# Reordering of the attention prologue: delayed first V-weight load, statistics broadcast, first modulation block, transpose copies and filler matmuls

A Trainium2 kernel in Tile, reviewed for correctness before it was run.

## The reference

~~~python
import jax, jax.numpy as jnp
from jax import lax
import numpy as np
D_MODEL = 1024
BATCH = 1
SEQ = 128
DEPTH = 2
DEC_BATCH = 1
DEC_SEQ = 256
PAST_LEN = 128
GRID_W = 64
N_MIXERS = 2
N_ATTN_LAYERS = (DEPTH + 1) // 2
N_GMLP_LAYERS = DEPTH // 2
N_HEADS = 16
HEAD_DIM = D_MODEL // N_HEADS
NA_ROWS = 8
NA_COLS = 16
Q_BLOCK = 128
CHUNK = 128
GMLP_WIDTH = 2 * D_MODEL
GMLP_GROUPS = 16
GMLP_GROUP_DIM = GMLP_WIDTH // GMLP_GROUPS
FFN_DIM = 2816
CONV_W = 3
EPS = 1e-6
kernel_name = 'hybrid_natten_gmlp_diffusion_step'
def rmsnorm(x, g):
    xf = x.astype(jnp.float32)
    y = xf * lax.rsqrt(jnp.mean(xf * xf, axis=-1, keepdims=True) + EPS)
    return (y * g.astype(jnp.float32)).astype(x.dtype)
def layernorm(x, g):
    xf = x.astype(jnp.float32)
    xc = xf - jnp.mean(xf, axis=-1, keepdims=True)
    y = xc * lax.rsqrt(jnp.mean(xc * xc, axis=-1, keepdims=True) + EPS)
    return (y * g.astype(jnp.float32)).astype(x.dtype)
def adaln(cond, w_ada, b_ada):
    mod = jax.nn.silu(cond) @ w_ada + b_ada
    return jnp.split(mod[:, None, :], 6, axis=-1)
def modulate(h, shift, scale):
    return h * (1 + scale) + shift
def qkv_proj(h, w_qkv):
    B, T, _ = h.shape
    qkv = (h @ w_qkv).reshape(B, T, 3, N_HEADS, HEAD_DIM)
    qkv = jnp.transpose(qkv, (2, 0, 3, 1, 4))
    return qkv[0], qkv[1], qkv[2]
def merge_heads(o):
    B, H, T, Dh = o.shape
    return jnp.transpose(o, (0, 2, 1, 3)).reshape(B, T, H * Dh)
def context_attention(q, k, v):
    B, H, S, Dh = q.shape
    nb = S // Q_BLOCK
    scale = HEAD_DIM ** -0.5
    qb = jnp.moveaxis(q.reshape(B, H, nb, Q_BLOCK, Dh), 2, 0)
    def block(qi):
        s = jnp.einsum('bhqd,bhkd->bhqk', qi, k).astype(jnp.float32) * scale
        p = jax.nn.softmax(s, axis=-1).astype(v.dtype)
        return jnp.einsum('bhqk,bhkd->bhqd', p, v)
    o = lax.map(block, qb)
    return jnp.moveaxis(o, 0, 2).reshape(B, H, S, Dh)
def neighbourhood_attention(q, k, v, k_ctx, v_ctx, rpb):
    B, H, T, Dh = q.shape
    rows = T // GRID_W
    kh = min(NA_ROWS, rows)
    n_win = kh * NA_COLS
    scale = HEAD_DIM ** -0.5
    qg = q.reshape(B, H, rows, GRID_W, Dh)
    kg = k.reshape(B, H, rows, GRID_W, Dh)
    vg = v.reshape(B, H, rows, GRID_W, Dh)
    r_idx = jnp.arange(rows)
    row_start = jnp.clip(r_idx - kh // 2, 0, rows - kh)
    cols = jnp.arange(GRID_W)
    col_start = jnp.clip(cols - NA_COLS // 2, 0, GRID_W - NA_COLS)
    col_idx = col_start[:, None] + jnp.arange(NA_COLS)[None, :]
    col_off = col_idx - cols[:, None] + (NA_COLS - 1)
    def row_block(args):
        q_r, r, rs = args
        k_blk = lax.dynamic_slice_in_dim(kg, rs, kh, axis=2)
        v_blk = lax.dynamic_slice_in_dim(vg, rs, kh, axis=2)
        k_win = k_blk[:, :, :, col_idx, :]
        v_win = v_blk[:, :, :, col_idx, :]
        row_off = rs + jnp.arange(kh) - r + (NA_ROWS - 1)
        bias = jnp.transpose(rpb[:, row_off][:, :, col_off], (0, 2, 1, 3))
        s_win = (jnp.einsum('bhqd,bhiqjd->bhqij', q_r, k_win).astype(jnp.float32) * scale
                 + bias.astype(jnp.float32)).reshape(B, H, GRID_W, n_win)
        s_ctx = jnp.einsum('bhqd,bhcd->bhqc', q_r, k_ctx).astype(jnp.float32) * scale
        p = jax.nn.softmax(jnp.concatenate([s_win, s_ctx], axis=-1), axis=-1).astype(v.dtype)
        p_win = p[..., :n_win].reshape(B, H, GRID_W, kh, NA_COLS)
        p_ctx = p[..., n_win:]
        return (jnp.einsum('bhqij,bhiqjd->bhqd', p_win, v_win)
                + jnp.einsum('bhqc,bhcd->bhqd', p_ctx, v_ctx))
    o = lax.map(row_block, (jnp.moveaxis(qg, 2, 0), r_idx, row_start))
    return jnp.moveaxis(o, 0, 2).reshape(B, H, T, Dh)
def chunk_gmlp(h, w_in, g_v, w_s, b_s, w_out):
    B, T, _ = h.shape
    nc = T // CHUNK
    z = jax.nn.gelu(h @ w_in)
    u, vv = jnp.split(z, 2, axis=-1)
    vv = layernorm(vv, g_v).reshape(B, nc, CHUNK, GMLP_GROUPS, GMLP_GROUP_DIM)
    mixed = jnp.einsum('gpq,bnqgc->bnpgc', w_s, vv) + jnp.transpose(b_s)[:, :, None]
    return (u * mixed.reshape(B, T, GMLP_WIDTH)) @ w_out
def conv_ffn(h, w_up, w_conv, b_conv, w_down):
    T = h.shape[1]
    a = h @ w_up
    pad = CONV_W // 2
    ap = jnp.pad(a, ((0, 0), (pad, pad), (0, 0)))
    a = sum(ap[:, j:j + T] * w_conv[j] for j in range(CONV_W)) + b_conv
    g, val = jnp.split(a, 2, axis=-1)
    return (jax.nn.silu(g) * val) @ w_down
def setup_inputs(seed: int = 0) -> dict:
    key = jax.random.key(seed)
    ks = jax.random.split(key, 24)
    D, E, F, G = D_MODEL, GMLP_WIDTH, FFN_DIM, GMLP_GROUPS
    nrm = jax.random.normal
    return {
        'x_prompt': nrm(ks[0], (BATCH, SEQ, D), jnp.float32),
        'x_sample': nrm(ks[1], (DEC_BATCH, DEC_SEQ, D), jnp.float32),
        'cache_k': nrm(ks[2], (DEC_BATCH, N_ATTN_LAYERS, N_HEADS, PAST_LEN, HEAD_DIM), jnp.float32),
        'cache_v': nrm(ks[3], (DEC_BATCH, N_ATTN_LAYERS, N_HEADS, PAST_LEN, HEAD_DIM), jnp.float32),
        'c': nrm(ks[4], (DEC_BATCH, D), jnp.float32),
        'c_ctx': nrm(ks[5], (D,), jnp.float32),
        'w_ada': nrm(ks[6], (DEPTH, D, 6 * D), jnp.float32) * D ** -0.5,
        'b_ada': nrm(ks[7], (DEPTH, 6 * D), jnp.float32) * 0.01,
        'norm_mix_g': 1.0 + 0.02 * nrm(ks[8], (DEPTH, D), jnp.float32),
        'norm_ffn_g': 1.0 + 0.02 * nrm(ks[9], (DEPTH, D), jnp.float32),
        'norm_final_g': 1.0 + 0.02 * nrm(ks[10], (D,), jnp.float32),
        'w_qkv': nrm(ks[11], (N_ATTN_LAYERS, D, 3 * D), jnp.float32) * D ** -0.5,
        'w_attn_out': nrm(ks[12], (N_ATTN_LAYERS, D, D), jnp.float32) * D ** -0.5,
        'rpb': 0.2 * nrm(ks[13], (N_ATTN_LAYERS, N_HEADS, 2 * NA_ROWS - 1, 2 * NA_COLS - 1), jnp.float32),
        'w_gmlp_in': nrm(ks[14], (N_GMLP_LAYERS, D, 2 * E), jnp.float32) * D ** -0.5,
        'g_gmlp_v': 1.0 + 0.02 * nrm(ks[15], (N_GMLP_LAYERS, E), jnp.float32),
        'w_spatial': nrm(ks[16], (N_GMLP_LAYERS, G, CHUNK, CHUNK), jnp.float32) * CHUNK ** -0.5,
        'b_spatial': 1.0 + 0.01 * nrm(ks[17], (N_GMLP_LAYERS, G, CHUNK), jnp.float32),
        'w_gmlp_out': nrm(ks[18], (N_GMLP_LAYERS, E, D), jnp.float32) * E ** -0.5,
        'w_ffn_up': nrm(ks[19], (DEPTH, D, 2 * F), jnp.float32) * D ** -0.5,
        'w_ffn_conv': nrm(ks[20], (DEPTH, CONV_W, 2 * F), jnp.float32) * CONV_W ** -0.5,
        'b_ffn_conv': 0.01 * nrm(ks[21], (DEPTH, 2 * F), jnp.float32),
        'w_ffn_down': nrm(ks[22], (DEPTH, F, D), jnp.float32) * F ** -0.5,
    }
def reference(x_prompt, x_sample, cache_k, cache_v, c, c_ctx, w_ada, b_ada, norm_mix_g,
              norm_ffn_g, norm_final_g, w_qkv, w_attn_out, rpb, w_gmlp_in, g_gmlp_v,
              w_spatial, b_spatial, w_gmlp_out, w_ffn_up, w_ffn_conv, b_ffn_conv, w_ffn_down):
    x = x_prompt
    ks_new, vs_new = [], []
    for l in range(DEPTH):
        sm, cm, gm, sf, cf, gf = adaln(c_ctx[None, :], w_ada[l], b_ada[l])
        h = modulate(rmsnorm(x, norm_mix_g[l]), sm, cm)
        j = l // N_MIXERS
        if l % N_MIXERS == 0:
            q, k, v = qkv_proj(h, w_qkv[j])
            mix = merge_heads(context_attention(q, k, v)) @ w_attn_out[j]
            ks_new.append(k)
            vs_new.append(v)
        else:
            mix = chunk_gmlp(h, w_gmlp_in[j], g_gmlp_v[j], w_spatial[j], b_spatial[j], w_gmlp_out[j])
        x = x + gm * mix
        h = modulate(rmsnorm(x, norm_ffn_g[l]), sf, cf)
        x = x + gf * conv_ffn(h, w_ffn_up[l], w_ffn_conv[l], b_ffn_conv[l], w_ffn_down[l])
    y_prompt = rmsnorm(x, norm_final_g)
    state_k = jnp.stack(ks_new, axis=1)
    state_v = jnp.stack(vs_new, axis=1)
    x = x_sample
    for l in range(DEPTH):
        sm, cm, gm, sf, cf, gf = adaln(c, w_ada[l], b_ada[l])
        h = modulate(rmsnorm(x, norm_mix_g[l]), sm, cm)
        j = l // N_MIXERS
        if l % N_MIXERS == 0:
            q, k, v = qkv_proj(h, w_qkv[j])
            o = neighbourhood_attention(q, k, v, cache_k[:, j], cache_v[:, j], rpb[j])
            mix = merge_heads(o) @ w_attn_out[j]
        else:
            mix = chunk_gmlp(h, w_gmlp_in[j], g_gmlp_v[j], w_spatial[j], b_spatial[j], w_gmlp_out[j])
        x = x + gm * mix
        h = modulate(rmsnorm(x, norm_ffn_g[l]), sf, cf)
        x = x + gf * conv_ffn(h, w_ffn_up[l], w_ffn_conv[l], b_ffn_conv[l], w_ffn_down[l])
    y_sample = rmsnorm(x, norm_final_g)
    return (y_prompt, y_sample, state_k, state_v)
_drawn_inputs = setup_inputs
def setup_inputs(seed=0):
    import zlib
    import numpy as np
    out = dict(_drawn_inputs(seed))
    spreads = {}
    factors = {'norm_mix_g': 3.261,
     'norm_ffn_g': 2.982,
     'norm_final_g': 24.02,
     'rpb': 22.872,
     'g_gmlp_v': 186.898,
     'b_spatial': 200.0,
     'b_ffn_conv': 7.213,
     'cache_k': 8.0,
     'cache_v': 8.0}
    for name, (base, spread) in spreads.items():
        noise = np.random.default_rng([zlib.crc32(name.encode()), seed]).standard_normal(out[name].shape)
        drawn = base * np.exp(spread * noise) if base else spread * noise
        out[name] = __import__('jax').numpy.asarray(drawn.astype(out[name].dtype))
    for name, factor in factors.items():
        out[name] = (out[name] * factor).astype(out[name].dtype)
    return out
~~~

## The kernel before

This version passed the check below.

Parts that the change does not touch are left out, as marked.

~~~python
from contextlib import ExitStack
import concourse.bass as bass
import concourse.tile as tile
from concourse import mybir
from concourse.masks import make_identity
from concourse._compat import with_exitstack
F32 = mybir.dt.float32
F32R = mybir.dt.float32r
BF16 = mybir.dt.bfloat16
AF = mybir.ActivationFunctionType
ALU = mybir.AluOpType
AX = mybir.AxisListType
P = 128
D = 1024
KD = D // P
NPR = 128
NSA = 256
NT = NPR + NSA
GROUPS = ((0, 0, NPR), (1, NPR, NT))
HD = 64
NPAIR = 8
E2 = 2048
NG = 16
FF = 2816
KF = FF // P
EPS = 1e-6
FAR = 1e30
SM, CM, GM, SF, CF, GF = range(6)
O_MIXG, O_FFNG, O_FIN, O_GV, O_CW, O_CB = 0, 16, 32, 40, 56, 320
NPRM = 408
ADA_BUFS = 2
@with_exitstack
def backbone(ctx: ExitStack, tc: tile.TileContext, x_in, cond_in, condr_in, b_ada_in, prm_in,
# ... lines 34 to 36 left out
    PSUM = bass.MemoryType.PSUM
    cst = ctx.enter_context(tc.tile_pool(name="cst", bufs=1))
    stg = ctx.enter_context(tc.tile_pool(name="stg", bufs=3))
    whp = ctx.enter_context(tc.tile_pool(name="whp", bufs=5))
    wlp = ctx.enter_context(tc.tile_pool(name="wlp", bufs=5))
    adp = ctx.enter_context(tc.tile_pool(name="adp", bufs=ADA_BUFS))
    hp = ctx.enter_context(tc.tile_pool(name="hp", bufs=1))
    tmp = ctx.enter_context(tc.tile_pool(name="tmp", bufs=1))
    ps_mm = ctx.enter_context(tc.tile_pool(name="ps_mm", bufs=3, space=PSUM))
    ps_sc = ctx.enter_context(tc.tile_pool(name="ps_sc", bufs=2, space=PSUM))
    ps_ta = ctx.enter_context(tc.tile_pool(name="ps_ta", bufs=1, space=PSUM))
    ps_tb = ctx.enter_context(tc.tile_pool(name="ps_tb", bufs=1, space=PSUM))
    ps_ad = ctx.enter_context(tc.tile_pool(name="ps_ad", bufs=1, space=PSUM))
    def bank(pool):
        return pool.tile([P, 512], F32, name="bank", tag="bank")
# ... lines 52 to 54 left out
    xs = [wlp.tile([P, D], F32R, name="lo", tag="lo").bitcast(F32) for _ in range(3)]
    for b in range(3):
        (nc.sync, nc.scalar)[b % 2].dma_start(xs[b], x_in[b])
    x = [cst.tile([P, NT], F32, name=f"x{k}") for k in range(KD)]
    cond = cst.tile([P, KD, 2], F32, name="cond")
    nc.gpsimd.dma_start(cond, cond_in)
    b_ada = cst.tile([P, 2, 48], F32, name="b_ada")
    nc.gpsimd.dma_start(b_ada, b_ada_in)
    prm = cst.tile([P, NPRM], F32, name="prm")
    nc.gpsimd.dma_start(prm, prm_in)
    zero = cst.tile([P, 1], F32, name="zero")
    nc.vector.memset(zero, 0.0)
    nc.scalar.activation(zero, zero, AF.Silu)
    fill = cst.tile([P, 512], BF16, name="fill")
    nc.vector.memset(fill, 1.0)
    cond_s = cst.tile([P, KD, 32], F32, name="cond_s")
    nc.vector.memset(cond_s, 0.0)
    ident = cst.tile([P, P], F32, name="ident")
    make_identity(nc, ident)
    ones = cst.tile([P, P], F32, name="ones")
    nc.vector.memset(ones, 1.0)
    mhalf = cst.tile([P, 4], F32, name="mhalf")
# ... lines 77 to 79 left out
    def load(src, ahead=0):
        a, b = src.shape[1], src.shape[2]
        n = a * b
        st = stg.tile([P, 1024], F32, name="st", tag="st")
        hi = whp.tile([P, 1024], F32R, name="hi", tag="hi")
        nc.sync.dma_start(st[:, :n].rearrange("p (a b) -> p a b", b=b), src)
        lo = wlp.tile([P, 1024], F32R, name="lo", tag="lo")
# ... lines 87 to 98 left out
    mods = [cst.tile([P, 6, KD, 2], F32, name=f"mod{l}") for l in range(2)]
# ... lines 100 to 106 left out
    def ada_tile(ring):
        tag = ("adw", "adb")[ring % 2]
        return adp.tile([P, D], F32, name=tag, tag=tag)
# ... lines 110 to 118 left out
    def ada_products(w):
# ... lines 120 to 127 left out
        sb = tmp.tile([P, 256], F32, name="ada_sb", tag="ada_sb")
        nc.scalar.copy(sb[:, :P], pa[:, :P])
        return sb
    def ada_turned(f, sb, tp):
        nc.tensor.transpose(tp[:, :P], sb[:, :P], ident)
        t = tp[:, :P].rearrange("p (h q r) -> p h q r", h=2, r=32)
        m = mods[0][:, 0:2, f]
# ... lines 135 to 139 left out
    class Ada:
        def __init__(self):
            order = [(0, SF), (0, CF)]
            self.todo = [(l, pc, k) for l, pc in order for k in range(KD)]
            self.ready = []
            self.pa = self.done = None
        def load(self, n):
            for _ in range(n):
                if len(self.ready) == ADA_BUFS or not self.todo:
                    return
                l, pc, k = self.todo.pop(0)
                t = ada_tile(0)
                nc.sync.dma_start(t, w_ada[k * P:(k + 1) * P, (pc - GM) * D:(pc - GM + 1) * D])
                self.ready.append((l, pc, k, t))
        def run(self, n):
            for _ in range(n):
                self.one(*self.ready.pop(0))
        def one(self, l, pc, k, t):
            if k == 0:
                self.pa = bank(ps_ad)
            for j in range(4):
                nc.tensor.matmul(self.pa[32 * j:32 * j + 32, 0:256], cond_s[:, k, :],
                                 t[:, 256 * j:256 * j + 256], start=(k == 0),
                                 stop=(k == KD - 1), tile_position=(0, 32 * j))
            if k == KD - 1:
                sb = tmp.tile([P, 256], F32, name="ada_sb", tag="ada_sb")
                nc.scalar.copy(sb, self.pa[:, 0:256])
                self.done = (l, pc, sb)
        def flush(self):
            if self.done is None:
                return
            l, pc, sb = self.done
            self.done = None
            tp = bank(ps_tb)
            for b in range(2):
                nc.tensor.transpose(tp[:, b * P:(b + 1) * P], sb[:, b * P:(b + 1) * P], ident)
            m = mods[l][:, pc]
            nc.vector.tensor_tensor(
                m.rearrange("p (j b) c -> p j b c", b=2),
                tp[:, 0:256].rearrange("p (b j r) -> p j b r", b=2, r=32)[:, :, :, 0:2],
                b_ada[:, l, pc * 8:pc * 8 + 8].rearrange("p (j b) -> p j b", b=2)
                .unsqueeze(3).to_broadcast([P, 4, 2, 2]), ALU.add)
            if pc == CF:
                gain(l, pc, slice(0, KD))
    ada = Ada()
    class AdaV:
        def __init__(self):
            self.cs = self.junk = None
            def both(l, p, q):
                return [(l, pc, k) for k in range(KD) for pc in (p, q)]
            def one(l, p):
                return [(l, p, k) for k in range(KD)]
            self.todo = (one(0, GM) + both(1, SM, CM)[:8]
                         + [t for k in range(KD) for t in ((0, GF, k), both(1, SM, CM)[8 + k])]
                         + one(1, GM) + both(1, SF, CF) + one(1, GF))
        def start(self, pool):
            self.cs = [pool.tile([P, D], F32, name=f"cs{c}") for c in range(2)]
            for c in range(2):
                nc.sync.dma_start(self.cs[c], condr_in[c:c + 1, :].partition_broadcast(P))
        def silu(self):
            for c in range(2):
                nc.scalar.activation(self.cs[c], self.cs[c], AF.Silu)
        def load(self, ring):
            l, pc, k = self.todo.pop(0)
            t = ada_tile(ring)
            nc.sync.dma_start(t, w_adaT[l, pc, k])
            return l, pc, k, t
        def half(self, c, l, pc, k, t):
            m = mods[l][:, pc, k]
            tc.keep_in_program_order(nc.vector.tensor_tensor_reduce(
                self.junk, t, self.cs[c], 1.0, 0.0, ALU.mult, ALU.add, m[:, c:c + 1]))
            if c:
                nc.vector.tensor_scalar(m, m, b_ada[:, l, pc * 8 + k:pc * 8 + k + 1], None, ALU.add)
                if pc in (CM, CF):
                    gain(l, pc, slice(k, k + 1))
        def run(self, n):
            for _ in range(n):
                block = self.load(len(self.todo))
                for c in range(2):
                    self.half(c, *block)
    ada_v = AdaV()
    def mod(l, pc, k, c):
        return mods[l][:, pc, k, c:c + 1]
    sq = {}
    def square(k, tag="t384", apart=True):
        sq["last"] = None
        if k == 0:
            sq["acc"] = tmp.tile([P, NT], F32, name="sqacc", tag="sqacc")
            nc.scalar.activation(sq["acc"], x[k], AF.Square)
            return
        t = tmp.tile([P, NT], F32, name="t384", tag=tag, bufs=2 if tag == "t384" else 1)
        nc.scalar.activation(t, x[k], AF.Square)
        if k < KD - 1 or not apart:
            nc.vector.tensor_tensor(sq["acc"], sq["acc"], t, ALU.add)
        else:
            sq["last"] = t
    def sums(pin=False, between=None):
        ss = bank(ps_tb)
        srcs = [src for src in (sq["acc"], sq["last"]) if src is not None]
        for i, src in enumerate(srcs):
            if i and between is not None:
                between()
            for b in range(3):
                mm = nc.tensor.matmul(ss[:, 2 * b:2 * b + 2], src[:, b * P:(b + 1) * P], ones[:, 0:2],
                                 start=(i == 0 and b == 0), stop=(i == len(srcs) - 1 and b == 2))
                if pin:
                    tc.keep_in_program_order(mm)
        return ss
    def inverse(ss):
        v = tmp.tile([P, 4], F32, name="rv", tag="rv", bufs=2)
        return rsqrt(ss[:, 0:6].rearrange("p (b c) -> p b c", c=2)[:, :, 0], v[:, 0:3], 1.0 / D)
    def rms():
        return spread(inverse(sums()))
    def spread(r):
        R = bank(ps_tb)
        for b in range(3):
            mm = nc.tensor.matmul(R[:, b * P:(b + 1) * P], r[:, b:b + 1].to_broadcast([P, P]), ident,
                                  start=True, stop=True)
        return R
    def rsqrt(src, v, scale):
        n = v.shape[1]
        nc.vector.tensor_scalar(v, src, scale, EPS, ALU.mult, ALU.add)
        y = tmp.tile([P, 4], F32, name="ry", tag="ry", bufs=2)[:, :n]
        nc.gpsimd.tensor_tensor(y, v, mhalf[:, :n], ALU.pow)
        t = tmp.tile([P, 4], F32, name="rt", tag="rt", bufs=2)[:, :n]
        nc.vector.tensor_tensor(t, y, y, ALU.mult)
        nc.vector.scalar_tensor_tensor(t, t, -0.5, v, ALU.mult, ALU.mult)
        r = tmp.tile([P, 4], F32, name="rr", tag="rr", bufs=2)[:, :n]
        nc.vector.scalar_tensor_tensor(r, t, 1.5, y, ALU.add, ALU.mult)
        return r
    hhi = hp.tile([P, KD, NT + 2], F32R, name="hhi")
    hlo = hp.tile([P, KD, NT + 2], F32R, name="hlo")
    def modulated(l, shift, scale, k, R):
        u = tmp.tile([P, NT], F32, name="t384", tag="t384", bufs=2)
        for c, a, b in GROUPS:
            nc.vector.scalar_tensor_tensor(u[:, a:b], x[k][:, a:b], mod(l, scale, k, c),
                                           R[:, a:b], ALU.mult, ALU.mult)
            nc.scalar.activation(hhi[:, k, a:b], u[:, a:b], AF.Identity,
                                 bias=mod(l, shift, k, c))
            nc.vector.scalar_tensor_tensor(hlo[:, k, a:b], u[:, a:b], mod(l, shift, k, c),
                                           hhi[:, k, a:b].bitcast(F32),
                                           ALU.add, ALU.subtract)
    def early(nxt, k):
        l, shift, scale = nxt
        split(hhi[:, k, NT:], hlo[:, k, NT:], mods[l][:, shift, k])
        for c, a, b in GROUPS:
            g = mod(l, scale, k, c)
            nc.scalar.activation(hhi[:, k, a:b], x[k][:, a:b], AF.Copy, scale=g)
            nc.vector.scalar_tensor_tensor(hlo[:, k, a:b], x[k][:, a:b], g,
                                           hhi[:, k, a:b].bitcast(F32), ALU.mult, ALU.subtract)
    def norm_first(nxt, units):
        w = [load(u) for u in units]
        Rp = rms()
        R = tmp.tile([P, 512], F32, name="R0", tag="R0")[:, :NT]
        nc.scalar.copy(R, Rp[:, :NT])
        ps = [bank(q) for q in (ps_mm, ps_mm, ps_sc, ps_ta)[:len(w)]]
        for k in range(KD):
            for wi, p in zip(w, ps):
                mac(p[:, :NT + 2], wsel(wi, k, slice(0, P)), h(k, slice(0, NT + 2)),
                    k == 0, k == KD - 1)
        for k in range(KD):
            modulated(*nxt, k, R)
        return ps, R
    def late(ps, R, wkp):
        t = wkp.tile([P, NT], F32, name="lt", tag="lt")
        c = wkp.tile([P, 2], F32, name="lc", tag="lc")
        nc.vector.tensor_tensor(t, ps[:, :NT], R, ALU.mult)
        nc.vector.tensor_copy(c, ps[:, NT:NT + 2])
        return t, c
    def h(k, s=slice(0, NT)):
        return hhi[:, k, s], hlo[:, k, s]
    def residual(l, gate, m, ps, nxt=None):
        for c, a, b in GROUPS:
            nc.vector.scalar_tensor_tensor(x[m][:, a:b], ps[:, a:b], mod(l, gate, m, c),
                                           x[m][:, a:b], ALU.mult, ALU.add)
        square(m, apart=nxt is None)
        if nxt is not None:
            early(nxt, m)
        if l == 1 and gate == GF:
            nc.scalar.activation(x[m], x[m], AF.Copy, scale=col(O_FIN + m))
    def wsel(w, k, s):
        return w[0][:, k, s], w[1][:, k, s]
    def attention(pool, wkp):
        mask = pool.tile([P, 64], F32, name="mask")
        nc.gpsimd.memset(mask, 0.0)
        for rr in range(2):
            mk = mask[64 * rr:64 * rr + 64]
            nc.gpsimd.affine_select(out=mk[:, 0:48], in_=mk[:, 0:48], pattern=[[1, 48]],
                                    compare_op=ALU.is_ge, fill=FAR, base=8,
                                    channel_multiplier=-1)
            nc.gpsimd.affine_select(out=mk[:, 16:64], in_=mk[:, 16:64], pattern=[[-1, 48]],
                                    compare_op=ALU.is_ge, fill=FAR, base=7 - 16,
                                    channel_multiplier=1)
        V = pool.tile([P, 3, D], F32, name="V")
        cv = pool.tile([P, D], F32, name="cv")
        ohi = [pool.tile([P, NT], F32R, name=f"ohi{t}") for t in range(6)] + [hhi[:, t, :NT] for t in (6, 7)]
        olo = [pool.tile([P, NT], F32R, name=f"olo{t}") for t in range(6)] + [hlo[:, t, :NT] for t in (6, 7)]
        acc = [bank(q) for q in (ps_mm, ps_mm, ps_mm, ps_sc, ps_sc, ps_ta)]
        idle = bank(ps_ad)
        def busy(n, o):
            for _ in range(n):
                nc.tensor.matmul(o, fill[:, 0:P], fill, start=True, stop=True)
        def v_load(k):
            st = stg.tile([P, 1024], F32, name="st", tag="st")
            nc.sync.dma_start(st, w_v[k])
            return st
        def v_high(st):
            hi = whp.tile([P, 1024], F32R, name="hi", tag="hi")
            lo = wlp.tile([P, 1024], F32R, name="lo", tag="lo")
            nc.scalar.copy(hi, st)
            return st, hi, lo
        def v_low(w, a=0, b=1024):
            st, hi, lo = w
            nc.vector.tensor_tensor(lo[:, a:b], st[:, a:b], hi[:, a:b].bitcast(F32), ALU.subtract)
        def shaped(k, R, between=None):
            u = tmp.tile([P, NT], F32, name="t384", tag="t384", bufs=2)
            for c, a, b in GROUPS:
                nc.vector.scalar_tensor_tensor(u[:, a:b], x[k][:, a:b], mod(0, CM, k, c),
                                               R[:, a:b], ALU.mult, ALU.mult)
                nc.scalar.activation(hhi[:, k, a:b], u[:, a:b], AF.Identity, bias=mod(0, SM, k, c))
            if between is not None:
                between()
            for c, a, b in GROUPS:
                nc.vector.scalar_tensor_tensor(hlo[:, k, a:b], u[:, a:b], mod(0, SM, k, c),
                                               hhi[:, k, a:b].bitcast(F32), ALU.add, ALU.subtract)
        def turn_x(k, o, bs):
            for b in bs:
                nc.tensor.transpose(o[:, b * P:b * P + P], xs[b][:, k * P:k * P + P], ident)
        def copy_x(k, o):
            (nc.scalar.copy if k % 2 else nc.vector.tensor_copy)(x[k], o[:, :NT])
        aw = {0: ada_load(0)}
        st = [v_load(0)]
        busy(8, idle)
        ssq = tmp.tile([P, 4], F32, name="ssq", tag="ssq")
        junk = whp.tile([P, D], F32R, name="hi", tag="hi").bitcast(F32)
        for b in range(3):
            if b == 1:
                jv = whp.tile([P, D], F32R, name="hi", tag="hi").bitcast(F32)
                nc.vector.tensor_tensor_reduce(jv, xs[b], xs[b], 1.0, 0.0, ALU.mult, ALU.add, ssq[:, b:b + 1])
            else:
                nc.scalar.activation(junk, xs[b], AF.Square, accum_out=ssq[:, b:b + 1])
            for k in range(6):
                turn_x(k, acc[k], (b,))
            busy(1, idle)
        nc.scalar.activation(cond_s[:, :, 0:2], cond, AF.Silu)
        r = rsqrt(ssq[:, 0:3], tmp.tile([P, 4], F32, name="rv", tag="rv", bufs=2)[:, 0:3], 1.0 / D)
        aw[1] = ada_load(1, True)
        st.append(v_load(1))
        for k in range(6):
            copy_x(k, acc[k])
        busy(4, idle)
        Rp = spread(r)
        sb = ada_products(aw.pop(0))
        aw[2] = ada_load(2)
        st.append(v_load(2))
        for k in (6, 7):
            turn_x(k, acc[k - 2], range(3))
        w = v_high(st.pop(0))
        ada_turned(0, sb, acc[5][:, NT:512])
        shaped(0, Rp, lambda: v_low(w, 0, 512))
        R = tmp.tile([P, 512], F32, name="R0", tag="R0")[:, :NT]
        nc.scalar.copy(R, Rp[:, :NT])
        for k in (6, 7):
            copy_x(k, acc[k - 2])
        v_low(w, 512, 1024)
        busy(5, acc[3])
        def v_part(k, w, parts):
            hl = [p.rearrange("p (a b) -> p a b", b=D) for p in w[1:]]
            for half, b in parts:
                mac(acc[3 * half + b], h(k, slice(b * P, (b + 1) * P)),
                    (hl[0][:, 0, 512 * half:512 * half + 512], hl[1][:, 0, 512 * half:512 * half + 512]),
                    k == 0, k == KD - 1)
        def v_out(half):
            for b in range(3):
                (nc.scalar.copy if b != 1 else nc.vector.tensor_copy)(
                    V[:, b, 512 * half:512 * half + 512], acc[3 * half + b])
        parts = [(half, b) for half in range(2) for b in range(3)]
        for k in range(KD - 1):
            if k:
                w2 = v_high(st.pop(0))
                v_low(w2)
            v_part(k, w, parts[:1])
            sb = ada_products(aw.pop(k + 1))
            if k == 5:
                ada_v.start(csp)
            if k + 3 < KD:
                aw[k + 3] = ada_load(k + 3)
                st.append(v_load(k + 3))
            v_part(k, w, parts[1:2])
            ada_turned(k + 1, sb, bank(ps_tb))
            if not k:
                w2 = v_high(st.pop(0))
            shaped(k + 1, R, None if k else lambda: v_low(w2))
            v_part(k, w, parts[2:])
            w = w2
        allm = slice(0, P)
        HS = (slice(0, HD), slice(HD, P))
        KPARTS = ((V[:, 1], 0), (cv, 256), (V[:, 2], 512))
        def weights():
            for t in range(NPAIR):
                yield w_qk[1, t]
                yield w_qk[0, t]
            yield from (w_o[m] for m in range(KD))
        coming = weights()
        staged, units = [], []
        def fetch():
            src = next(coming, None)
            if src is None:
                return
            st = stg.tile([P, 1024], F32, name="st", tag="st")
            nc.sync.dma_start(st.rearrange("p (a b) -> p a b", b=P), src)
            staged.append(st)
        def ready():
            st = staged.pop(0)
            hi = whp.tile([P, 1024], F32R, name="hi", tag="hi")
            lo = wlp.tile([P, 1024], F32R, name="lo", tag="lo")
            split(hi, lo, st)
            fetch()
            units.append(tuple(p.rearrange("p (a b) -> p a b", b=P) for p in (hi, lo)))
        def products():
            w, p = units.pop(0), bank(ps_mm)
            for k in range(KD):
                mac(p[:, :NT], wsel(w, k, allm), h(k), k == 0, k == KD - 1)
            return p
        def cache(t):
            ck = wkp.tile([P, P], F32, name="ck", tag="ck", bufs=1)
            nc.sync.dma_start(ck, ckT_in[:, t, :])
            return ck
        def keys(t, ck, p):
            k = [wkp.tile([P, 512], F32R, name=n, tag=n) for n in ("khi", "klo")]
            for o, src in ((256, ck), (0, p[:, 0:256]), (384, p[:, 256:384])):
                s = slice(o, o + src.shape[1])
                split(k[0][:, s], k[1][:, s], src)
            sk = wkp.tile([P, NPR], F32, name="sk", tag="sk", bufs=1)
            nc.scalar.copy(sk, p[:, 0:NPR])
            nc.gpsimd.dma_start(skT_out[:, t, :], sk)
            return k
        def queries(p):
            q = [wkp.tile([P, NT], F32R, name=n, tag=n) for n in ("qhi", "qlo")]
            s = -HD ** -0.5
            nc.scalar.activation(q[0], p[:, :NT], AF.Copy, scale=s)
            nc.vector.scalar_tensor_tensor(q[1], p[:, :NT], s, q[0].bitcast(F32), ALU.mult, ALU.subtract)
            return q
        bt = pool.tile([P, 2, 5, P], F32, name="bt")
        nc.gpsimd.memset(bt[:, :, 1], 0.0)
        nc.gpsimd.memset(bt[:, :, 3], 0.0)
        def bias_load(t):
            btr = wkp.tile([P, 2, 219], F32, name="btr", tag="btr", bufs=1)
            for rr in range(2):
                nc.sync.dma_start(
                    btr[64 * rr:64 * rr + 64],
                    bass.AP(rpb_in.tensor, rpb_in.offset + 2 * t * 465 + (5 - rr) * 31 - 48,
                            [[1, 64], [465, 2], [1, 219]]))
            return btr
        def bias(btr):
            for hh in range(2):
                v = btr[:, hh]
                slots = bass.AP(v.tensor, v.offset, [v.ap[0], (62, 3), (31, 2), (1, 64)])
                nc.vector.tensor_tensor(
                    bt[:, hh, 0::2].rearrange("p g (j c) -> p g j c", j=2),
                    mask.unsqueeze(1).unsqueeze(1).to_broadcast([P, 3, 2, 64]),
                    slots[:, :, :, ::-1], ALU.subtract)
        def scores(b, q, k, sc):
            for cols, qs, ks in ((slice(0, NT), NPR + b * P, slice(NPR, 512)),
                                 (slice(NT, 512), 0, slice(0, NPR)))[:2 - b]:
                for i, (qp, kp) in enumerate(((0, 0), (0, 1), (1, 0))):
                    for hh in range(2):
                        nc.tensor.matmul(sc[hh][:, cols], q[qp][HS[hh], qs:qs + P], k[kp][HS[hh], ks],
                                         start=i == 0, stop=i == 2)
        def exps(b, sc, pr, pc):
            st = wkp.tile([P, 3, 4], F32, name="st", tag="st", bufs=4)
            for hh in range(2):
                nc.vector.tensor_tensor_reduce(
                    sc[hh][:, :NT], sc[hh][:, :NT],
                    bt[:, hh, 2 - 2 * b:5 - 2 * b].rearrange("p g c -> p (g c)"),
                    1.0, 3e38, ALU.add, ALU.min, st[:, 0, hh:hh + 1])
            todo = [(pr[hh][:, b], sc[hh][:, :NT]) for hh in range(2)]
            if b == 0:
                for hh in range(2):
                    nc.vector.tensor_reduce(st[:, 0, 2 + hh:3 + hh], sc[hh][:, NT:512], AX.X, ALU.min)
                    todo.append((pc[hh], sc[hh][:, NT:512]))
            for i, (dst, src) in enumerate(todo):
                nc.scalar.activation(dst, src, AF.Exp, bias=st[:, 0, i:i + 1], scale=-1.0,
                                     accum_out=st[:, 1, i:i + 1])
            return st, [dst for dst, _ in todo]
        def normalized(st, ps):
            nc.vector.reciprocal(st[:, 2, :len(ps)], st[:, 1, :len(ps)])
            for i, p in enumerate(ps):
                nc.vector.tensor_scalar(p, p, st[:, 2, i:i + 1], None, ALU.mult)
        def turn(pr, pc):
            ta, tb = bank(ps_ta), bank(ps_tb)
            for g in range(3):
                for b in range(2):
                    o = g * 256 + b * P
                    nc.tensor.transpose((ta[:, o:o + P] if g < 2 else tb[:, o - 512:o - 512 + P]),
                                        pr[:, b, g * P:g * P + P], ident)
            nc.tensor.transpose(tb[:, 256:384], pc, ident)
            return ta, tb
        def turned(hh, two):
            pT = wkp.tile([P, 896], F32, name="pT", tag=f"pT{hh}", bufs=1)
            nc.scalar.copy(pT[:, 0:512], two[0])
            nc.scalar.copy(pT[:, 512:896], two[1][:, :384])
            return pT
        def values(t, pT, pv=None):
            pv = bank(ps_mm) if pv is None else pv
            def part(hh, cols, vv, o, n, start, stop):
                nc.tensor.matmul(pv[64 * hh:64 * hh + 64, cols], vv[:, P * t + 64 * hh:P * t + 64 * hh + 64],
                                 pT[hh][:, o:o + n], start=start, stop=stop, tile_position=(0, 64 * hh))
            for i, (vv, o) in enumerate(KPARTS):
                for hh in range(2):
                    part(hh, slice(NPR, NT), vv, o, 256, i == 0, i == 2)
            for hh in range(2):
                part(hh, slice(0, NPR), V[:, 0], 768, 128, True, True)
            split(ohi[t], olo[t], pv[:, :NT])
        for _ in range(3):
            fetch()
        kT, btr = cache(0), bias_load(0)
        nc.sync.dma_start(cv, cv_in)
        ada.load(2)
        blocks = [ada_v.load(1) for _ in range(2)]
        ready()
        v_part(KD - 1, w, parts[:3])
        v_out(0)
        v_part(KD - 1, w, parts[3:])
        ready()
        v_out(1)
        ada_v.silu()
        ada_v.junk = tmp.tile([P, D], BF16, name="junk", tag="R0")
        nc.gpsimd.dma_start(sv_out, V[:, 0, :])
        p = products()
        K = keys(0, kT, p)
        p = products()
        ready()
        bias(btr)
        Q = queries(p)
        kT, btr = cache(1), bias_load(1)
        ada.run(2)
        ada.load(2)
        old = None
        for t in range(NPAIR):
            last = t == NPAIR - 1
            pr = [wkp.tile([P, 2, NT], F32, name="pr", tag="pr", bufs=4) for _ in range(2)]
            pc = [wkp.tile([P, NPR], F32, name="pc", tag="pc", bufs=4) for _ in range(2)]
            sc = [bank(ps_sc) for _ in range(2)]
            scores(0, Q, K, sc)
            e = exps(0, sc, pr, pc)
            ada_v.half(0, *blocks[0])
            if old is not None:
                two = turn(*old[0])
            normalized(*e)
            if old is not None:
                pT = [turned(0, two)]
            if not last:
                p = products()
            ready()
            sc = [bank(ps_mm if last else ps_sc) for _ in range(2)]
            scores(1, Q, K, sc)
            if not last:
                K = keys(t + 1, kT, p)
            e = exps(1, sc, pr, pc)
            if last:
                break
            if old is not None:
                pT.append(turned(1, turn(*old[1])))
            bias(btr)
            normalized(*e)
            ada_v.half(1, *blocks.pop(0))
            p = products()
            ready()
            Q = queries(p)
            ada.flush()
            if old is not None:
                values(t - 1, pT)
            if t < NPAIR - 2:
# ... lines 614 to 619 left out
        out = {}
        def output(m, ks, pool=None):
            if m not in out:
                out[m] = (units.pop(0), bank(pool))
            for k in ks:
                mac(out[m][1][:, :NT], wsel(out[m][0], k, allm), (ohi[k], olo[k]), k == 0, k == KD - 1)
# ... lines 626 to 633 left out
        ready()
        ada_v.half(1, *blocks.pop(0))
        pT = [turned(0, turn(pr[0], pc[0]))]
        output(0, (6,))
# ... lines 638 to 644 left out
        for m in range(3, KD):
# ... lines 646 to 648 left out
            residual(0, GM, m - 3, out[m - 3][1], (0, SF, CF))
        written.__exit__(None, None, None)
        for m in range(KD - 3, KD):
            residual(0, GM, m, out[m][1], (0, SF, CF))
    def conv(l, i, ps, wkp, tag):
        t = wkp.tile([P, NT], F32, name=tag, tag=tag)
# ... lines 655 to 662 left out
    def ffn(l, pool, wkp, fill):
        ahi = [pool.tile([P, NT], F32R, name=f"ahi{i}") for i in range(KF)]
        alo = [pool.tile([P, NT], F32R, name=f"alo{i}") for i in range(KF)]
# ... lines 666 to 692 left out
        for m in range(KD):
            ada_v.run(2 if fill else 1)
            ps = bank(ps_mm if m % 2 else ps_sc)
            for k0, kn in ((0, 8), (8, 8), (16, 6)):
                w = load(w_down[l, m, :, k0:k0 + kn, :])
                for kk in range(kn):
                    k = k0 + kk
                    mac(ps[:, :NT], wsel(w, kk, allm), (ahi[k], alo[k]), k == 0, k == KF - 1)
            residual(l, GF, m, ps, (1, SM, CM) if l == 0 else None)
    def gmlp(pool, wkp):
        vn = [pool.tile([P, 3, 512], F32, name="vn", tag="q", bufs=5) for _ in range(4)]
        bst = pool.tile([P, 3, 4, 6], F32, name="bst")
        mv = pool.tile([P, 3, 2], F32, name="mv")
        mhi = [pool.tile([P, NT], F32R, name=f"mhi{g}") for g in range(NG)]
# ... lines 707 to 709 left out
        for g in range(4):
            t, c = late(ps[g], R, wkp)
            u = pool.tile([P, NT], F32, name=f"u{g}")
# ... lines 713 to 715 left out
        for q in range(4):
            acc = [bank(ps_mm) for _ in range(3)]
            for s in range(4):
                w = load(w_gv[q, s])
                for kk in range(2):
                    k = 2 * s + kk
                    for b in range(3):
                        mac(acc[b], h(k, slice(b * P, (b + 1) * P)), wsel(w, kk, slice(0, 512)),
                            k == 0, k == KD - 1)
            ada_v.run(3)
            for b in range(3):
                d = vn[q][:, b, :]
                nc.scalar.activation(d, acc[b], AF.Gelu_apprx_tanh)
                nc.vector.bn_stats(bst[:, b, q, :], d)
        for b in range(3):
            nc.vector.bn_aggr(mv[:, b, :], bst[:, b])
        rstd = rsqrt(mv[:, :, 1], tmp.tile([P, 4], F32, name="rv", tag="rv", bufs=2)[:, 0:3], 1.0)
# ... lines 733 to 738 left out
        def u_part(g):
# ... lines 740 to 743 left out
            u = wkp.tile([P, NT], F32, name="u", tag="u", bufs=2)
# ... lines 745 to 747 left out
        for g in range(NG):
            if g % 2 == 0:
                ws = wkp.tile([P, 2, P], F32, name="ws", tag="ws")
                nc.sync.dma_start(ws, wsT_in[:, g:g + 2, :])
                bs = wkp.tile([P, 2, P], F32, name="bs", tag="bs")
# ... lines 753 to 758 left out
            m = wkp.tile([P, 3, P], F32, name="m", tag="m")
# ... lines 760 to 764 left out
            if g % 4 == 0:
                lo4 = pool.tile([P, 4, NT], F32R, name="mlo", tag="q", bufs=5)
# ... lines 767 to 782 left out
    csp = ctx.enter_context(tc.tile_pool(name="cs", bufs=1))
    with tc.tile_pool(name="att", bufs=1) as pool, tc.tile_pool(name="attw", bufs=2) as wkp:
        attention(pool, wkp)
    ada_v.junk = csp.tile([P, D], BF16, name="junk")
    with tc.tile_pool(name="ffn0", bufs=1) as pool, tc.tile_pool(name="ffn0w", bufs=2) as wkp:
        ffn(0, pool, wkp, True)
    with tc.tile_pool(name="gm", bufs=1) as pool, tc.tile_pool(name="gmw", bufs=2) as wkp:
        gmlp(pool, wkp)
    with tc.tile_pool(name="ffn1", bufs=1) as pool, tc.tile_pool(name="ffn1w", bufs=2) as wkp:
        ffn(1, pool, wkp, False)
    with tc.tile_pool(name="fin", bufs=1) as pool:
# ... lines 794 to 802 left out
        for b in range(3):
            for half in range(2):
                y = pool.tile([P, 512], F32, name=f"y{b}{half}")
                if half:
                    nc.scalar.activation(y, turned[b][half], AF.Copy, scale=r[:, b:b + 1])
                else:
                    nc.vector.tensor_scalar(y, turned[b][half], r[:, b:b + 1], None, ALU.mult)
                (nc.sync, nc.scalar)[half].dma_start(y_out[b, :, 512 * half:512 * half + 512], y)
def _layout(inp):
    import numpy as np
    A = {n: np.asarray(a) for n, a in inp.items()}
# ... lines 814 to 845 left out
_OUTS = (("y", (3, P, D)), ("skT", (P, NPAIR, NPR)), ("sv", (P, D)))
def kernel(**inputs):
# ... lines 848 to 852 left out
    for name, a in _layout(inputs).items():
        a = np.ascontiguousarray(a)
        arrays[f"in_{name}"] = a
        args.append(nc.dram_tensor(f"in_{name}", a.shape, mybir.dt.from_np(a.dtype),
                                   kind="ExternalInput").ap())
    for name, shape in _OUTS:
        args.append(nc.dram_tensor(f"out_{name}", shape, F32, kind="ExternalOutput").ap())
# ... lines 860 to 864 left out
    sv = r["out_sv"].reshape(NPR, 16, HD).transpose(1, 0, 2).reshape(1, 1, 16, NPR, HD)
    return (np.ascontiguousarray(y[:NPR])[None], np.ascontiguousarray(y[NPR:])[None],
            np.ascontiguousarray(sk), np.ascontiguousarray(sv))
~~~

## The change

The change shortens the start of the attention phase. The first V-weight load is held back behind the arrival of the last input block, so that the input DMAs get the bandwidth first. The first adaLN products are issued ahead of the broadcast of the inverse norms, and their turned result goes into the bank used for filler matmuls, so it no longer shares a bank with the input transposes. Copies out of PSUM are reordered and fewer filler matmuls are issued.

~~~diff
--- before.py
+++ after.py
@@ -338,10 +338,12 @@
         idle = bank(ps_ad)
         def busy(n, o):
             for _ in range(n):
                 nc.tensor.matmul(o, fill[:, 0:P], fill, start=True, stop=True)
-        def v_load(k):
+        def v_load(k, after=None):
             st = stg.tile([P, 1024], F32, name="st", tag="st")
+            if after is not None:
+                nc.gpsimd.tensor_copy(st[:, 0:1], after)
             nc.sync.dma_start(st, w_v[k])
             return st
         def v_high(st):
             hi = whp.tile([P, 1024], F32R, name="hi", tag="hi")
@@ -367,9 +369,9 @@
                 nc.tensor.transpose(o[:, b * P:b * P + P], xs[b][:, k * P:k * P + P], ident)
         def copy_x(k, o):
             (nc.scalar.copy if k % 2 else nc.vector.tensor_copy)(x[k], o[:, :NT])
         aw = {0: ada_load(0)}
-        st = [v_load(0)]
+        st = [v_load(0, xs[2][:, 0:1])]
         busy(8, idle)
         ssq = tmp.tile([P, 4], F32, name="ssq", tag="ssq")
         junk = whp.tile([P, D], F32R, name="hi", tag="hi").bitcast(F32)
         for b in range(3):
@@ -384,26 +386,25 @@
         nc.scalar.activation(cond_s[:, :, 0:2], cond, AF.Silu)
         r = rsqrt(ssq[:, 0:3], tmp.tile([P, 4], F32, name="rv", tag="rv", bufs=2)[:, 0:3], 1.0 / D)
         aw[1] = ada_load(1, True)
         st.append(v_load(1))
-        for k in range(6):
+        for k in (5, 4, 3, 0, 1, 2):
             copy_x(k, acc[k])
-        busy(4, idle)
-        Rp = spread(r)
         sb = ada_products(aw.pop(0))
         aw[2] = ada_load(2)
         st.append(v_load(2))
+        Rp = spread(r)
+        w = v_high(st.pop(0))
+        ada_turned(0, sb, idle)
         for k in (6, 7):
             turn_x(k, acc[k - 2], range(3))
-        w = v_high(st.pop(0))
-        ada_turned(0, sb, acc[5][:, NT:512])
         shaped(0, Rp, lambda: v_low(w, 0, 512))
         R = tmp.tile([P, 512], F32, name="R0", tag="R0")[:, :NT]
         nc.scalar.copy(R, Rp[:, :NT])
+        v_low(w, 512, 1024)
         for k in (6, 7):
             copy_x(k, acc[k - 2])
-        v_low(w, 512, 1024)
-        busy(5, acc[3])
+        busy(3, acc[3])
         def v_part(k, w, parts):
             hl = [p.rearrange("p (a b) -> p a b", b=D) for p in w[1:]]
             for half, b in parts:
                 mac(acc[3 * half + b], h(k, slice(b * P, (b + 1) * P)),
~~~

## The check

The check is the build for the chip, then a run in the instruction-level simulator with its race detector on. The run must end, and the outputs must be finite and agree with the reference within bounds. The ways it can end:

A. it passes
B. a data race: two accesses to the same memory (SBUF, PSUM or DRAM) that nothing orders, a PSUM bank conflict among them
C. a semaphore race: a wait that different increments can meet, or an increment or clear that is not ordered with a wait and can change what the wait sees
D. deadlock or hang: instructions wait on each other for ever, whether the build finds the cycle, the simulator stops, or the run times out
E. NaN or inf turns up in an output or on the way
F. wrong values: finite, but they differ from the reference by more than the check allows
G. a read of memory that was never written or still holds another tile's data, or an access out of bounds
H. the build refuses the kernel: no space, an operand or instruction that the hardware rules do not allow, or a check of the builder such as low-precision accumulation
I. the chip stops the program with an error

## The review, before the run

**PSUM slots, the place of least trust.** The pools hold 3 + 2 + 1 + 1 + 1 = 8 banks, which is all of PSUM per the Trainium skill's PSUM page. `acc` takes `ps_mm` ×3, `ps_sc` ×2 and `ps_ta`. All six are first written by `turn_x` and stay live until the V products have been copied out. `idle = bank(ps_ad)` is first written by `busy(8, idle)` and takes the only `ps_ad` slot. Only `ps_tb` remains besides.

`ada_products` needs a bank for `pa`. Its allocation line is not shown, but the old order settles it. There, `Rp = spread(r)` took `ps_tb` before `ada_products(aw.pop(0))`. `Rp` is released only after `shaped(0, Rp, ...)`, which reads `mod(0, CM, 0, c)`. That value comes from `ada_turned(0, sb, ...)`, hence from `sb`, hence from `pa`. With `pa` in `ps_tb` the old version could not have been scheduled, and it passed. The six `acc` banks are also excluded, so `pa` is in `ps_ad`, as in `Ada.one` (`self.pa = bank(ps_ad)`).

In the old code the last access to `idle` was `busy(4, idle)`, before `ada_products`. `idle` was released and `pa` took the slot. The change removes that call and adds `ada_turned(0, sb, idle)` after `ada_products`. A tile is released only after all of its accessors, so the chain is now:

- The first matmul into `pa` waits for the one `ps_ad` slot, which `idle` holds.
- The release of `idle` waits for the transpose in `ada_turned(0, sb, idle)` and for the vector reads of it.
- That transpose waits for `sb`, written by `nc.scalar.copy(sb[:, :P], pa[:, :P])`.
- That copy waits for the matmuls into `pa`.

This is a closed cycle with one slot. Tiles of one tag are first written in code order, and `idle` has already been written before `pa`, so reordering cannot break the cycle. Tile should find it at build time.

**Delayed load.** `nc.gpsimd.tensor_copy(st[:, 0:1], after)` reads `xs[2]` after its DMA and makes the first write of `st`. The DMA then overwrites the column, and Tile orders that write-after-write. The `xs[2]` DMA precedes this one on the sync queue and GpSimd waits on nothing later, so no cycle arises here. Source and destination are both float32 views of [128, 1] in SBUF. Three `st` tiles are requested before the first is consumed, against three slots.

**`ps_tb`.** `spread(r)` now follows `ada_products`. `Rp` lives until `shaped(0, ...)` and `nc.scalar.copy(R, Rp[:, :NT])`, and the loop's `bank(ps_tb)` comes afterwards. This is safe on its own.

**`acc` reuse.** `copy_x` in the order 5, 4, 3, 0, 1, 2 covers all six indices once. `turn_x` for k = 6, 7 overwrites `acc[4]` and `acc[5]` after those copies were issued, and Tile orders the reuse. `busy(3, acc[3])` follows the read of `acc[3]`, and `v_part` restarts the bank with its start flag at k = 0.

**Splits.** `v_low` still covers columns 0–512 and 512–1024 before `v_part(0, ...)`.

**Numerics, shapes and races.** The arithmetic is unchanged. `tp[:, :P]` fits the [128, 512] bank. Filler results are never read, because the transpose overwrites the columns that are used. Every new access goes through a tracked tile, so no unordered pair appears.

The one gap is the unseen allocation of `pa`. Every other pool is excluded by the bank count and by the version that passed.

Chances: A 4%, B 1%, C 0.5%, D 92%, E 0.5%, F 0.5%, G 0.5%, H 1%, I 0%.

Forecast: D

## The result

The version deadlocked.

~~~text
DeadlockException: Deadlock detected!
Tile bank_243 (needed by I-244, InstMatmult from kernel.py::125) is waiting for a slot of tag 'bank' (without tag= or offset=, a tile's tag is its name) of pool 'ps_ad' (bufs=1); all of that tag's slots are held by bank_176.
Tile adw_262 (needed by I-263, InstDMACopy from kernel.py::117) is waiting for a slot of tag 'adw' (without tag= or offset=, a tile's tag is its name) of pool 'adp' (bufs=2); all of that tag's slots are held by adw_177, adw_229.
If the tiles on a line above must be live at the same time, raise bufs= for their tag or give some of them another tag.
  line 861, in kernel: with tile.TileContext(nc) as tc:
~~~

## The repair

A later version passed the same check. Against the failing version:

~~~diff
--- before.py
+++ after.py
@@ -388,19 +388,19 @@
         aw[1] = ada_load(1, True)
         st.append(v_load(1))
         for k in (5, 4, 3, 0, 1, 2):
             copy_x(k, acc[k])
         sb = ada_products(aw.pop(0))
         aw[2] = ada_load(2)
         st.append(v_load(2))
         Rp = spread(r)
         w = v_high(st.pop(0))
-        ada_turned(0, sb, idle)
+        ada_turned(0, sb, acc[5][:, NT:512])
         for k in (6, 7):
             turn_x(k, acc[k - 2], range(3))
         shaped(0, Rp, lambda: v_low(w, 0, 512))
         R = tmp.tile([P, 512], F32, name="R0", tag="R0")[:, :NT]
         nc.scalar.copy(R, Rp[:, :NT])
         v_low(w, 512, 1024)
         for k in (6, 7):
             copy_x(k, acc[k - 2])
         busy(3, acc[3])
~~~

## Why

The cause is one changed call, `ada_turned(0, sb, idle)`, together with the single slot of `ps_ad` (`bufs=1`).

Code order matters here.

1. `idle = bank(ps_ad)` is first written by `busy(8, idle)` and takes the only `ps_ad` slot. The three `busy(1, idle)` calls follow in the `for b in range(3)` loop.
2. `sb = ada_products(aw.pop(0))` then needs a bank of its own for its matmuls. The message names it as bank_243, wanted in pool `ps_ad` by an InstMatmult at line 125, which lies in the left-out body of `ada_products` (lines 120 to 127).
3. `ada_turned(0, sb, idle)` comes after that. It writes `idle` again through `nc.tensor.transpose(tp[:, :P], sb[:, :P], ident)`, and the left-out lines after it then read the result through the view `t`.

The holder, bank_176, is the earlier tile and the waiter, bank_243, the later one. That order alone would be harmless, since the holder would normally be released first. But a tile's release depends on all its accessors, and the last accessor of `idle` now lies behind `ada_products`.

The chain is closed. The matmul into bank_243 waits for the release of bank_176. That release waits for the transpose into `idle`, and the transpose waits for `sb`. `sb` is written by `nc.scalar.copy(sb[:, :P], pa[:, :P])`, which waits for the matmuls into `pa`, bank_243. In the version that passed, the last use of `idle` was `busy(4, idle)`, before `ada_products`, so its release needed nothing from `pa`.

The second waiter in the message fits as a consequence. Numbers 176 and 177 follow each other just as `idle = bank(ps_ad)` and `aw = {0: ada_load(0)}` do. adw_229 and adw_262 then fit `ada_load(1, True)` and `ada_load(2)`. If so, the third load waits because the tile of the first is still to be read by the blocked products, and the tag `adw` has two slots in `adp`. This mapping is inferred, because the body of `ada_load` is left out.

The repair changes one line, to `ada_turned(0, sb, acc[5][:, NT:512])`. The last use of `idle` is then the third `busy(1, idle)`, before `ada_products`, so `ps_ad` can be released for `pa`. The target `acc[5]` is a `ps_ta` bank that is live anyway. Its columns 384 to 511 are free, because `turn_x` and `copy_x` use only the first 384 (`NT`). This removes the cycle itself; it does not merely silence the check.

Everything else in the change stays in the repaired version, which passed. The delayed `v_load(0, xs[2][:, 0:1])`, the moved `Rp = spread(r)`, the new `copy_x` order, the moved `v_low` and the reduced filler matmuls are therefore not the cause. Dropping `busy(4, idle)` is not the cause either.

The old contents of `idle` were never needed: they are filler results. What blocked the build was the lifetime of the tile, not its data. A fresh `bank(ps_ad)` taken after `ada_products` should also break the cycle (not run). The evidence does not show what either choice costs in time.

## On a chip

Nothing would reach a chip: the message is a DeadlockException raised when the TileContext is left, so the build yields no program to run. The cycle is in the allocation of slots, and the values held in `idle` before the transpose are never read. This rests on the tool message and the code.

## The review in hindsight

The review named the cause and the right letter.

The deciding step was to compare the last access to `idle` before and after the change: "In the old code the last access to `idle` was `busy(4, idle)`, before `ada_products`." From there it followed the release through `sb` back to `pa`.

The allocation of `pa` was not in view. The review recovered it by exclusion: six banks lie in `acc`, and `ps_tb` would already have blocked the version that passed, because `Rp` was held there at least until `shaped(0, Rp, ...)`. The message confirms the result with pool `ps_ad` and line 125.

The review did not count the slots of `adp`, which appear with the second waiter in the message. They need no separate repair, so nothing turned on this.

## What to carry to other kernels

When a change gives an old scratch tile one more use, find its new last access and list every tile of the same pool and tag that is first written in between. With `bufs=1`, if that last access depends on such a tile, the slot can never be released, even when the old contents no longer matter. In a deadlock message with several waiters, look for the line that closes a cycle by itself; the others may only be queued behind it.
